# A change to a kernel

A Trainium2 kernel in raw Bass. Each change is traced through the code before it is run; then its result is given, and at the end why.

## The inputs

From the reference program:

~~~python
D_MODEL = 1024
BATCH = 1
SEQ = 512
DEPTH = 2
N_MEM = 256
NORM_EPS = 1e-6
ROPE_THETA = 500000.0
HEAD_DIM = 64
ROT_DIM = HEAD_DIM // 4
BLOCK = 128
LRU_WIDTH = D_MODEL
LRU_HEADS = 4
LRU_HEAD_DIM = LRU_WIDTH // LRU_HEADS
CONV_WIDTH = 4
LRU_C = 8.0
B_HEADS = 8
B_WIDTH = B_HEADS * HEAD_DIM
DILATED_PATTERN = ((128, 1), (512, 4), (2048, 16))
C_HEADS = 16
C_KV_HEADS = 2
C_WINDOW = 128
C_Q_WIDTH = C_HEADS * HEAD_DIM
C_KV_WIDTH = C_KV_HEADS * HEAD_DIM
C_QKV = C_Q_WIDTH + 2 * C_KV_WIDTH
XA_HEADS = 4
XA_HEAD_DIM = 128
XA_WIDTH = XA_HEADS * XA_HEAD_DIM
D_FF = -(-8 * D_MODEL // (3 * 256)) * 256
AB_IN = 2 * LRU_WIDTH + 3 * B_WIDTH
AB_SPLITS = (LRU_WIDTH, 2 * LRU_WIDTH, 2 * LRU_WIDTH + B_WIDTH, 2 * LRU_WIDTH + 2 * B_WIDTH)
AB_OUT = LRU_WIDTH + B_WIDTH
N_EVEN = (DEPTH + 1) // 2
N_ODD = DEPTH // 2
NEG = -1e30
kernel_name = "hybrid_rglru_dilated_swa_sink_block"
~~~

The reference program's inputs, by name, type and shape:

~~~text
x: float32 [1, 512, 1024]
mem: float32 [1, 256, 1024]
mix_norm: float32 [2, 1024]
ab_w_in: float32 [1, 1024, 3584]
lru_conv_w: float32 [1, 4, 1024]
lru_conv_b: float32 [1, 1024]
lru_wa: float32 [1, 4, 256, 256]
lru_ba: float32 [1, 4, 256]
lru_wx: float32 [1, 4, 256, 256]
lru_bx: float32 [1, 4, 256]
lru_lambda: float32 [1, 1024]
ab_w_out: float32 [1, 1536, 1024]
c_w_qkv: float32 [1, 1024, 1280]
c_b_qkv: float32 [1, 1280]
c_sinks: float32 [1, 16]
c_w_out: float32 [1, 1024, 1024]
c_b_out: float32 [1, 1024]
xa_norm: float32 [2, 1024]
xa_mem_norm: float32 [2, 1024]
xa_wq: float32 [2, 1024, 512]
xa_wkv: float32 [2, 1024, 1024]
xa_wo: float32 [2, 512, 1024]
ffn_norm: float32 [2, 1024]
ffn_w_gate_up: float32 [2, 1024, 5632]
ffn_w_down: float32 [2, 2816, 1024]
final_norm: float32 [1024]
~~~

## The kernel

This version passes the check below. Parts that the changes do not touch are left out, as marked.

~~~python
import concourse.bass as bass
from concourse import mybir
from contextlib import ExitStack
F32 = mybir.dt.float32
F32R = mybir.dt.float32r
ALU = mybir.AluOpType
ACT = mybir.ActivationFunctionType
AX = mybir.AxisListType
P = 128
T = 512
D = 1024
DB = D // P
# ... lines 13 to 18 left out
HD = 64
# ... lines 20 to 26 left out
SLOTS = 4
CHUNK = (12, 10)
# ... lines 29 to 65 left out
ROT = HD // 4
# ... lines 67 to 121 left out
def trunk(nc, x, mem, w_in, w_gates, w_out0, w_qkv, w_out1, xa_wq, xa_wkv, xa_wo, w_gate_up, w_down,
          vectors, gains, mask0, mask1, rope_cos, rope_sin, identity, out):
    ctx = ExitStack()
    with ctx:
# ... lines 126 to 144 left out
        w_hi = at("w_hi", [P, SLOTS, 2, 512], F32R, z_wh)
        w_lo = at("w_lo", [P, SLOTS, 2, 512], F32R, z_raw)
# ... lines 147 to 188 left out
        quad_v = at("quad_v", [P, 2, 4, 4, P], F32, z_x)
        quad_v_lo = at("quad_v_lo", [P, 2, 4, 4, P], F32R, z_x)
        copied = {n: at(f"copied_{n}", [P, QHALF], F32, z_mv + 1024 * i) for i, n in enumerate(("c1", "c5", "u2", "u3"))}
        gain = at("gain", [P, D], F32, z_y + 8192)
        row_sq = at("row_sq", [P, 2 * TB, BANK], F32, z_zh)
        y_out = at("y_out", [P, TB, D], F32, z_zl)
        sq = at("sq", [P, 2, T], F32, z_const)
        acc = at("acc", [P, T], F32, z_const + 4096)
        rstd = at("rstd", [P, T], F32, z_const + 6144)
        ident = at("ident", [P, P], F32, z_const + 8192)
        ones_r = at("ones_r", [P, P], F32R, z_const + 8704)
        ones = ones_r[:].bitcast(F32)
        vec = at("vec", [P, NCOL], F32, z_const + 9216)
        z_small = z_const + 9216 + (4 * NCOL + 31) // 32 * 32
        small = at("small", [P, 8 * 8], F32, z_small)
        neg_sinks = at("neg_sinks", [P, C_HEADS], F32, z_small + 32)
        root = at("root", [P, 1], F32, z_small + 4640)
        stat = at("stat", [P, 3, 6, TB], F32, z_small + 256)
        cos_t = at("cos_t", [P, T], F32, z_small + 544)
        sin_t = at("sin_t", [P, T], F32, z_small + 2592)
        rms_tok = at("rms_tok", [P, 2 * TB], F32, z_small + 4672)
        stat0 = at("stat0", [P, 3, 5, 2 * TB], F32, z_small + 4704)
        mem_rstd = at("mem_rstd", [P, M], F32, z_small + 5184)
        rms_q = at("rms_q", [P, 2 * TB], F32, z_small + 6208)
        acc_hi, acc_lo = at("acc_hi", [P, T], F32R, z_const + 6144), at("acc_lo", [P, T], F32R, z_const + 4096)
        assert z_small + 6240 <= nc.sbuf_usable_end, (z_small + 6240, nc.sbuf_usable_end)
        ps = ctx.enter_context(nc.psum_tensor("ps", [P, 8, BANK], F32))
        flat = ps[:, :, :].rearrange("p b n -> p (b n)")
        def bank(group, m):
            return (group % 2) * 4 + m
        def quad_block(q, i, j, lo=False):
            return (quad_raw_lo if lo else quad_raw)[:, 2 * (q % 2) + i - 1, :, P * (j - 1):P * j]
        def kind_full(q, i):
            if i in (1, 2):
                return quad_block(q, i, 1)
            if i == 3:
                return quad_block(q, 2, 2)
            return quad_v[:, q % 2, {5: 0, 6: 1, 7: 2, 4: 3}[i]]
        def kind_lo(q, i):
            if i in (1, 2):
                return quad_block(q, i, 1, True)
            if i == 3:
                return quad_block(q, 2, 2, True)
            return quad_v_lo[:, q % 2, {5: 0, 6: 1, 7: 2, 4: 3}[i]]
        def kind_hi(i):
            return quad_hi[:, KIND_SLOT[i]]
        def runs():
            return [(l, c) for l in (0, 1) for c in (0, 1)]
        AFTER_RUN = {UNIT0[f"down{l}{c}"] + j: (QUAD0[l, c] + QUADS[c], j) for l, c in runs() for j in range(SLOTS)}
        def last_unit_done(eng, l, c):
            if c == 0:
                eng.wait_ge(s_ff, 4 * PLAIN * (l + 1))
            else:
                eng.wait_ge(s_done, TOLD[f"down{l}0"] + DB)
        def slot_left(eng, l, c, slot):
            if slot < SLOTS - 1:
                eng.wait_ge(s_used, UNIT0[f"down{l}{c}"] if slot == 2 else UNIT0[f"down{l}{c}"] - SLOTS + slot + 2)
            else:
                last_unit_done(eng, l, c)
        def sem(name):
            return ctx.enter_context(nc.semaphore(name))
        def v(name, m=0, n=1):
            return vec[:, COL[name] + m:COL[name] + m + n]
        s_ident, s_vec, s_rope, s_mask = [sem(n) for n in ("s_ident", "s_vec", "s_rope", "s_mask")]
        s_x = [sem(f"s_x_quarter{i}") for i in range(QUARTERS)]
        s_x1 = sem("s_x_second_tile")
        s_mem = sem("s_mem")
        s_raw = [sem(f"s_raw{i}") for i in range(SLOTS)]
        s_raw_first = [sem("s_first_raw_left"), sem("s_first_raw_right")]
        s_hi_first = sem("s_first_high_half")
        s_begun = sem("s_weight_begun")
        s_hi = sem("s_weight_hi")
        s_lo = sem("s_weight_lo")
        s_lo_first = sem("s_weight_lo_first_half")
        s_used = sem("s_weight_used")
        s_free = [sem("s_banks_free0"), sem("s_banks_free1")]
        s_done = sem("s_projected_tiles")
# ... lines 266 to 271 stand in the diff
        s_v, s_wh, s_wl = sem("s_weight_sums"), sem("s_quad_weight_hi"), sem("s_quad_weight_lo")
        s_p, s_cp, s_c = sem("s_products"), sem("s_copied"), sem("s_quarters")
        s_q_silu, s_q_prod, s_q_hi = sem("s_quad_silu"), sem("s_quad_prod"), sem("s_quad_f_hi")
        s_h = sem("s_h")
        s_sq = sem("s_sq")
        s_acc = sem("s_acc")
        s_ach, s_acl = sem("s_acc_hi"), sem("s_acc_lo")
        s_zh = sem("s_z_hi")
        s_zl = sem("s_z_lo")
        s_sum = sem("s_sum")
        s_rms = sem("s_rms")
        s_diag = sem("s_token_rstd_diagonal")
        s_tok_sum, s_tok_rms, s_tok = sem("s_token_sum"), sem("s_token_rms"), sem("s_token_rstd")
        s_qk = sem("s_qk_scaled")
        s_rstd = sem("s_rstd")
        s_dve, s_act = sem("s_dve_chain"), sem("s_act_chain")
        s_const = sem("s_const")
        s_xp, s_c0, s_xc = sem("s_x_scaled"), sem("s_conv_first"), sem("s_conv")
        s_xch, s_xcl = sem("s_conv_hi"), sem("s_conv_lo")
        s_y_done, s_y, s_yg = sem("s_y_done"), sem("s_y_scaled"), sem("s_gelu")
        s_sp_e, s_sp = sem("s_exp_lambda"), sem("s_softplus")
        s_gate, s_gx = sem("s_gate_i"), sem("s_gated_input")
        s_at, s_lq, s_ls = sem("s_decay"), sem("s_one_minus_a2"), sem("s_input_scale")
        s_rec, s_rech, s_recl = sem("s_rec"), sem("s_rec_hi"), sem("s_rec_lo")
        s_v0 = sem("s_v0")
        s_qkv1, s_qkv1b, s_q1_done = sem("s_qkv1"), sem("s_qkv1_biased"), sem("s_q1_done")
        s_pack, s_spread = [sem(f"s_pack{i}") for i in range(3)], [sem(f"s_spread{i}") for i in range(3)]
        s_rot = sem("s_packs_rotated")
        s_v1p, s_v1 = sem("s_v1_turned"), sem("s_v1")
        s_ms = sem("s_mem_rms")
        s_mh, s_ml = sem("s_mem_hi"), sem("s_mem_lo")
        s_xh, s_xl = sem("s_cross_hi"), sem("s_cross_lo")
        s_pth = sem("s_prob_turned_hi")
        s_rows, s_fin_o = [sem("s_rows_left"), sem("s_rows_right")], [sem("s_final_left"), sem("s_final_right")]
        s_gained, s_mean = sem("s_left_gained"), sem("s_left_mean")
        s_out = sem("s_out")
        ATTN = {}
        xattn_sems = {"s_" + s: sem(f"s_xattn_{s}")
                      for s in ("scores", "max", "read", "exp", "rden", "prob", "turned", "pt", "head", "o_hi", "o_lo", "filler")}
        for name in ("xattn0", "xattn1"):
            a = dict(name=name, heads=XH, before=XH * int(name[-1]), **xattn_plan(), **xattn_sems)
            a["bank"] = lambda i, g=GROUP0[name]: (i + 4 * (g % 2)) % 8
            a["o_banks"] = [a["bank"](i) for i in (6, 7)]
            a["prob"] = [at(f"prob_{name}{i}", [P, a["width"]], F32, z_zh + 4 * a["width"] * i) for i in range(3)]
            z_turned = z_zh + 12 * a["width"]
            homes = [z_turned, z_turned + 8 * a["t_width"], z_x]
            a["prob_th"] = [at(f"prob_th_{name}{i}", [P, a["t_width"]], F32R, o) for i, o in enumerate(homes)]
            a["prob_tl"] = [at(f"prob_tl_{name}{i}", [P, a["t_width"]], F32R, o + 4 * a["t_width"]) for i, o in enumerate(homes)]
            assert z_turned + 16 * a["t_width"] <= z_raw
            ATTN[name] = a
        mx = dict(name="mixer", before=0, **mixer_plan())
        mx_bank = lambda i, g=GROUP0["mixer"]: (i + 4 * (g % 2)) % 8
        mx["s_banks"], mx["k_banks"] = [mx_bank(0), mx_bank(1)], [mx_bank(2), mx_bank(3)]
        mx["t_banks"], mx["o_banks"] = [mx_bank(4), mx_bank(5)], [mx_bank(6), mx_bank(7)]
        wide = 4 * mx["width"]
        early = [z_fh, z_fh + wide, z_fh + 2 * wide, z_fl]
        mx["prob"] = [at(f"prob_mixer{n}", [P, mx["width"]], F32, o)
                      for n, o in enumerate(early + early[:2] + [z_zh + 4 * wide, z_zh + 5 * wide])]
        early = [z_fl + wide, z_fl + 2 * wide]
        mx["prob_t"] = [at(f"prob_t_mixer{n}", [P, mx["width"]], F32, o)
                        for n, o in enumerate(early + early + [z_zh + wide * i for i in range(4)])]
        assert 3 * wide <= 4 * DB * T and z_zh + 6 * wide <= z_raw
        for s in ("scores", "max", "exp", "rden", "prob", "turned", "pt_dve", "pt_act", "head", "o_hi", "o_lo",
                  "filler", "filled"):
            mx["s_" + s] = sem(f"s_mixer_{s}")
        def wait_copied(eng, n, c):
            if c == 0:
                eng.wait_ge(mx["s_pt_dve"], n + 1)
            else:
                eng.wait_ge(mx["s_pt_act"], 2 * n + c)
        def turns_of(s):
            if 4 <= s < STEPS + 4:
                return [((s - 4) // 3, *divmod(k, 3)) for k in (2 * ((s - 4) % 3), 2 * ((s - 4) % 3) + 1)]
            return []
        def output_of(s):
            return (s - 7) // 3 if 7 <= s < STEPS + 7 and s % 3 == 1 else None
        wn = dict(name="window", before=0, **window_plan())
# ... lines 349 to 368 left out
        def loop(eng, count, body):
            if count == 1:
                body(0)
            elif count > 1:
                with eng.Fori(0, count) as i:
                    body(i)
        def free_needed(group):
            return 4 * (group // 2)
        block = ctx.enter_context(nc.Block())
        @block.sync
        def _(sp):
# ... lines 380 to 383 left out
            def unit(u, parts):
# ... lines 385 to 389 left out
                elif u_static >= SLOTS:
                    sp.wait_ge(s_used, u - SLOTS + 2)
                for lo, hi, src in parts:
                    sp.dma_start(raw[:, u_static % SLOTS, :, lo:hi], src).then_inc(s_raw[u_static % SLOTS], 32 // len(parts))
            def rows(w, r0, col, n=512):
                return w[r0:r0 + 2 * P, bass.ds(col, n)].rearrange("(a p) n -> p a n", p=P)
            def stream(name, w, units, col0=0, first=0, count=None, order=None):
                n = GROUPS[name] if count is None else count
                u0 = UNIT0[name] + first * units
                def body(i):
                    keep = seen[0]
                    for j in range(units):
                        unit(u0 + units * i + j, [(0, 512, rows(w, 2 * P * (order[j] if order else j), (first + i) * 512 + col0))])
                    seen[0] = keep + units
                if units % SLOTS == 0:
                    loop(sp, n, body)
                    seen[0] = u0 + n * units
# ... lines 407 to 409 left out
            def ff(l, c):
# ... lines 411 to 419 left out
                for n in range(QUADS[c]):
                    q = QUAD0[l, c] + n
                    col = f0 + 256 * (n // 2 + (0 if c else PLAIN)) + D_FF * (n % 2)
                    for half in range(2):
# ... lines 424 to 426 left out
                        elif half == 0:
# ... lines 428 to 434 left out
            def keys_rest():
                sp.wait_ge(s_qkv1b, 5)
                for e, r in enumerate((slice(0, HD - ROT), slice(HD + ROT, P))):
                    for half, to in enumerate((slice(0, HD - ROT), slice(HD + ROT, P))):
                        sp.dma_start(k1[to, e, :], k1_in[r, :]).then_inc(s_spread[0], 16)
            def keys_turned():
                sp.wait_ge(s_rot, 3)
                row = 32 * PACKS[0].index(DB)
                for e in range(2):
                    for to in (slice(HD - ROT, HD), slice(HD, HD + ROT)):
# ... lines 445 to 465 left out
            for i in range(Y_UNITS):
                if i == 0:
                    for t in range(4):
                        sp.wait_ge(s_qk, 4 + t + 1)
                        sp.dma_start(pack0[1][32 * t:32 * t + 32, :], k0[HD - ROT:HD + ROT, t, :]).then_inc(s_pack[1], 16)
                if i == 2:
                    sp.wait_ge(s_rot, 2)
                    for t in range(4):
                        sp.dma_start(k0[HD - ROT:HD + ROT, t, :], pack0[1][32 * t:32 * t + 32, :]).then_inc(s_spread[1], 16)
# ... lines 475 to 509 left out
            for t in range(TB):
                for half in range(2):
                    c = slice(half * BANK, (half + 1) * BANK)
                    if (t, half) == (TB - 1, 0):
                        continue
# ... lines 515 to 518 left out
        def _(pool):
            def normalise(a, n):
                pool.wait_ge(a["s_rden"], a["before"] + n + 1)
# ... lines 522 to 544 left out
            def high_part(u, slot, u_static=None):
                if u_static in AFTER_RUN:
                    quads, j = AFTER_RUN[u_static]
                    pool.wait_ge(s_p, DONE[quads - 1, (5, 2, 3, 4)[j]])
                pool.wait_ge(s_raw[slot], (u - slot + SLOTS) * (32 // SLOTS))
                pool.sem_inc(s_begun, 1)
                pool.tensor_scalar(w_hi[:, slot], raw[:, slot], 1.0, 1.0, ALU.mult, ALU.mult).then_inc(s_hi, 1)
            def high(u0, u1):
                while u0 < u1 and (u0 % SLOTS or u0 in AFTER_RUN):
                    high_part(u0, u0 % SLOTS, u0)
                    u0 += 1
                def body(i):
                    for j in range(SLOTS):
                        high_part(i * SLOTS + (u0 + j), j)
                loop(pool, (u1 - u0) // SLOTS, body)
                for u in range(u0 + (u1 - u0) // SLOTS * SLOTS, u1):
                    high_part(u, u % SLOTS)
            first = UNIT0["mixer"]
            for side in range(2):
                c = slice(256 * side, 256 * side + 256)
                pool.wait_ge(s_raw_first[side], 16)
                pool.sem_inc(s_begun, 1)
                pool.tensor_scalar(w_hi[:, 0, 0, c], raw[:, 0, 0, c], 1.0, 1.0, ALU.mult, ALU.mult).then_inc(s_hi_first, 1)
            pool.wait_ge(s_hi, FIRST_UNITS)
            high(FIRST_UNITS, first + 2)
            for s in range(STEPS + 2):
                if s % 3 == 0 and s:
                    normalise_pair(s // 3 - 1, first + s + 2)
                else:
                    high(first + s + 2, first + s + 3)
            at_unit = first + STEPS + 4
            for name in ("xattn0", "xattn1"):
                if name == "xattn1":
                    first = UNIT0["window"]
                    high(at_unit, first + 5)
                    normalise_window(0, 0)
                    high(first + 5, first + 6)
                    normalise_window(0, 1)
                    normalise_window(1, 0)
                    high(first + 6, first + 7)
                    normalise_window(1, 1)
                    high(first + 7, first + 8)
                    normalise_window(2, 0)
                    normalise_window(2, 1)
                    normalise_window(3, 0)
                    high(first + 8, first + 9)
                    normalise_window(3, 1)
                    normalise_window(4, 0)
                    normalise_window(4, 1)
                    normalise_window(5, 0)
                    normalise_window(5, 1)
                    high(first + 9, first + 10)
                    normalise_window(6, 0)
                    normalise_window(6, 1)
                    normalise_window(7, 0)
                    normalise_window(7, 1)
                    at_unit = first + 10
                first = UNIT0[name]
                high(at_unit, first + 4)
                for n in range(XH - 1):
                    normalise(ATTN[name], n)
                high(first + 4, first + 5)
                normalise(ATTN[name], XH - 1)
                high(first + 5, first + 8)
                at_unit = first + 8
                l = int(name[-1])
                for c in range(2):
                    high(at_unit, UNIT0[f"down{l}{c}"])
                    at_unit = UNIT0[f"down{l}{c}"]
            high(at_unit, UNITS)
        @block.tensor
        def _(pe):
            def product(o, half, kk, c0, c1, rhi, rlo, start, stop, unit_starts):
                whi, wlo = w_hi[:, half, kk, c0:c1], w_lo[:, half, kk, c0:c1]
                ins = pe.matmul(o, whi, rhi, start=start, stop=False)
                if unit_starts:
# ... lines 621 to 628 stand in the diff
                        (m, kk) for m in range(4) for kk in range(2)]
                    if j == 0:
                        if g_static >= 2:
# ... lines 632 to 637 stand in the diff
                            before(k)
                        if hook and (j, x_) == (hook_at or (min(2, units - 1), 4)):
                            hook()
                        if (j, x_) in hooks:
                            hooks[j, x_]()
                        hi, lo = rhs(k)
                        ins = product(ps[:, bank(g_static, m), 0:n], half, kk, P * m, P * (m + 1), hi, lo,
                                      k == 0, k == 2 * units - 1, x_ == 0 and not (attention_told and j == 0))
                        if j == units - 1 and kk == 1:
                            ins.then_inc(done, 1)
            def opening():
                for k in range(DB):
                    j, kk = divmod(k, 2)
                    zh, zl = z_hi[:, k, :], z_lo[:, k, :]
                    if k == DB - 1:
                        token_sums()
                    if k == 0:
                        pe.wait_ge(s_hi_first, 1)
                    else:
                        pe.wait_ge(s_hi, j + 1)
                    pe.wait_ge(s_zh, k + 1)
                    for m in range(4):
                        if k == 0 and m == 2:
                            pe.wait_ge(s_hi_first, 2)
                        ins = pe.matmul(ps[:, m, :], w_hi[:, j, kk, P * m:P * (m + 1)], zh, start=k == 0, stop=False)
                        if m == 0 and kk == 0:
                            ins.then_inc(s_used, 1)
                    if k == 0:
                        pe.wait_ge(s_lo_first, 1)
                    else:
                        pe.wait_ge(s_lo, j + 1)
                    for m in range(4):
                        pe.matmul(ps[:, m, :], w_lo[:, j, kk, P * m:P * (m + 1)], zh, start=False, stop=False)
                    pe.wait_ge(s_zl, k + 1)
                    for m in range(4):
                        ins = pe.matmul(ps[:, m, :], w_hi[:, j, kk, P * m:P * (m + 1)], zl, start=False, stop=k == DB - 1)
                        if k == DB - 1:
                            ins.then_inc(s_done, 1)
            def stage(name, units, rhs, done, ready=None, norm=None, first=0):
                g0, u0, ng = GROUP0[name], UNIT0[name], GROUPS[name]
                hook = (lambda: (memory_sum if norm == "mem" else norm_sum)(norm, g0 + 1)) if norm else None
                if norm == "mix0":
                    opening()
                    group(g0 + 1, g0 + 1, u0 + units, u0 + units, units, rhs, done, hooks={
                        (0, 1): token_rows, (0, 4): lambda: pe.wait_ge(s_tok_rms, 1),
                        (0, 6): lambda: pe.wait_ge(s_rms, NORM["mix0"] + 1)})
                    return
                group(g0, g0, u0, u0, units, rhs, done, before=ready, hook=hook, first=first, only=ng == 1,
                      hook_at={"mem": (3, 4), "ffn1": (2, 5)}.get(norm))
                if norm == "mem":
                    pe.wait_ge(s_ms, 8)
                elif norm and ng > 1:
                    pe.wait_ge(s_rms, NORM[norm] + 1)
                rest, at_g, at_u = ng - 1, g0 + 1, u0 + units
                def body(i):
                    for s in range(2):
                        group(at_g + s, at_g + s + 2 * i, at_u + units * s, at_u + units * s + 2 * units * i,
                              units, rhs, done)
                if 2 * units % SLOTS == 0:
                    if rest // 2:
# ... lines 698 to 707 stand in the diff
                                       attention_told=told)
            def norm_sum(norm, g):
                if norm in SPLIT:
                    pe.wait_ge(s_acl, SPLIT[norm] + 1)
                else:
                    pe.wait_ge(s_acc, NORM[norm] + 1)
                pe.wait_ge(s_free[g % 2], free_needed(g))
                if norm[:2] == "xa":
                    for t in range(TB):
                        ins = pe.matmul(ps[:, bank(g, 3), t:t + 1], acc[:, t * P:(t + 1) * P], ones[:, 0:1],
                                        start=True, stop=True)
                    ins.then_inc(s_sum, 1)
                    return
                pe.matmul(ps[:, bank(g, 3), :], ones_r[:], acc_hi[:], start=True, stop=False)
                pe.matmul(ps[:, bank(g, 3), :], ones_r[:], acc_lo[:], start=False, stop=True).then_inc(s_sum, 1)
            g_sum = GROUP0["in_x"] + 1
            def token_sums():
                pe.wait_ge(s_acc, NORM["mix0"] + 1)
                for t in range(TB):
                    ins = pe.matmul(ps[:, bank(g_sum, 2), t:t + 1], acc[:, t * P:(t + 1) * P], ones[:, 0:1],
                                    start=True, stop=True)
                ins.then_inc(s_tok_sum, 1)
            def token_rows():
                pe.wait_ge(s_diag, TB)
                pe.matmul(ps[:, bank(g_sum, 3), :], ones[:], acc[:], start=True, stop=True).then_inc(s_sum, 1)
            def memory_sum(norm, g):
                pe.wait_ge(s_ms, 5)
                pe.wait_ge(s_free[g % 2], free_needed(g))
                pe.matmul(ps[:, bank(g, 2), 0:M], ones[:], mem_rstd[:], start=True, stop=True)
                for t in range(MB):
                    ins = pe.matmul(ps[:, bank(g, 3), t:t + 1], mem_rstd[:, t * P:(t + 1) * P], ones[:, 0:1],
                                    start=True, stop=True)
                ins.then_inc(s_ms, 1)
            def z(k):
                return z_hi[:, k, :], z_lo[:, k, :]
            def f(k):
                return f_hi[:, k, :], f_lo[:, k, :]
            def zf(k):
                return zf_hi[:, k, :], zf_lo[:, k, :]
            def quad_product(l, q, i, o, start):
                first_of_layer = q == QUAD0[l, 0]
                if first_of_layer:
                    pe.wait_ge(s_zql, 7 * l + Z_LOWS.index(i) + 1)
                pe.wait_ge(s_wl, LOW[q, i])
                for k in range(4):
                    whi, wlo = kind_hi(i)[:, k, :], kind_lo(q, i)[:, k, :]
                    zh, zl = zq_hi[:, i - 1, k, :], zq_lo[:, Z_SLOT[i], k, :]
                    pe.matmul(o, whi, zh, start=start and k == 0, stop=False, skip_group_check=True)
                    pe.matmul(o, whi, zl, start=False, stop=False, skip_group_check=True)
                    ins = pe.matmul(o, wlo, zh, start=False, stop=k == 3, skip_group_check=True)
                ins.then_inc(s_p, 1)
            def quads(l, c):
                g0, n_quads = GROUP0[f"quads{l}{c}"], QUADS[c]
                def home(n, i):
                    return ps[:, bank(g0 + n, i), 0:QHALF]
                def first_product(n):
                    pe.wait_ge(s_free[(g0 + n) % 2], free_needed(g0 + n))
                    quad_product(l, QUAD0[l, c] + n, 1, home(n, 0), True)
                first_product(0)
                for n in range(n_quads):
                    q = QUAD0[l, c] + n
                    a, b, d = home(n, 0), home(n, 1), home(n, 2)
                    quad_product(l, q, 5, d, True)
                    if n + 1 < n_quads:
                        quad_product(l, q, 2, b, True)
                        pe.wait_ge(s_cp, COPIED[q, "c1"])
                        quad_product(l, q, 6, a, False)
                        pe.wait_ge(s_cp, COPIED[q, "c5"])
                        quad_product(l, q, 3, d, False)
                        pe.wait_ge(s_cp, COPIED[q, "u2"])
                        quad_product(l, q, 7, a, False)
                        first_product(n + 1)
                    else:
                        pe.wait_ge(s_cp, COPIED[q, "c1"])
                        quad_product(l, q, 6, a, False)
                        quad_product(l, q, 2, b, True)
                        pe.wait_ge(s_cp, COPIED[q, "u2"])
# ... lines 785 to 791 left out
            def attention(a, l, fill, next_unit):
                g = GROUP0[a["name"]]
                pe.wait_ge(s_free[g % 2], free_needed(g))
                def scores(n):
# ... lines 796 to 798 left out
                    if n >= 2:
                        pe.wait_ge(a["s_read"], a["before"] + n - 1)
                    b0 = BANK * (a["bank"](0) + 2 * (n % 2))
                    for i, k0_, nk, c in a["scores"]:
# ... lines 803 to 806 left out
                        if n == 0 and i == 0:
                            ins.then_inc(s_used, 1)
# ... lines 809 to 811 left out
                def turns(n):
                    pe.wait_ge(a["s_prob"], a["before"] + n + 1)
                    if n >= 1:
                        pe.wait_ge(a["s_pt"], 2 * (a["before"] + n))
                    t0 = a["bank"](4) * BANK
                    for src, dst in a["turns"]:
                        ins = pe.transpose(flat[:, t0 + dst:t0 + dst + P], a["prob"][n % 3][:, src:src + P], ident[:])
                        if n == 2 and (src, dst) == a["turns"][0]:
                            ins.then_inc(s_used, 1)
                    ins.then_inc(a["s_turned"], 1)
                def values(n):
                    pe.wait_ge(a["s_pt"], 2 * (a["before"] + n + 1))
                    if n >= 2:
                        pe.wait_ge(a["s_o_lo"], a["before"] + n - 1)
                    for j, src, q0_, nq, start in a["values"]:
                        if n == 0:
                            pe.wait_ge(s_xl, 8 * l + 6 + j + 1)
                        o, c = ps[:, a["o_banks"][n % 2], q0_:q0_ + nq], slice(P * n, P * (n + 1))
# ... lines 830 to 852 left out
            def memory_keys(l, units, halves=(0, 1)):
                a, u0 = (mx, UNIT0["mixer"] + Y_UNITS) if l == 0 else (wn, UNIT0["window"] + Q_UNITS)
                for j in units:
# ... lines 856 to 858 left out
                    for m in [2 * e + i for e in halves for i in range(2)]:
                        o = ps[:, a["k_banks"][m // 2], (m % 2) * M:(m % 2 + 1) * M]
                        for kk in range(2):
                            k = 2 * j + kk
                            mh, ml = mem_hi[l][:, k, :], mem_lo[l][:, k, :]
                            whi, wlo = w_hi[:, half, kk, P * m:P * (m + 1)], w_lo[:, half, kk, P * m:P * (m + 1)]
                            ins = pe.matmul(o, whi, mh, start=k == 0 and m % 2 == 0, stop=False, skip_group_check=True)
                            if m == 0 and kk == 0:
                                ins.then_inc(s_used, 1)
# ... lines 868 to 871 left out
            def memory_values(l, j, tiles=range(MB)):
# ... lines 873 to 876 left out
                for t in tiles:
                    o = ps[:, a["o_banks"][t], :]
                    for kk in range(2):
                        k = 2 * j + kk
                        mh, ml = mem_h[:, k, t * P:(t + 1) * P], mem_l[:, k, t * P:(t + 1) * P]
                        ins = pe.matmul(o, mh, w_hi[:, half, kk, :], start=k == 0, stop=False)
                        if j and t == 0 and kk == 0:
                            ins.then_inc(s_used, 1)
                        pe.matmul(o, mh, w_lo[:, half, kk, :], start=False, stop=False)
                        ins = pe.matmul(o, ml, w_hi[:, half, kk, :], start=False, stop=k == DB - 1)
# ... lines 887 to 895 left out
            for hd in range(LRU_HEADS):
                g, u0 = GROUP0["gates"] + hd, UNIT0["gates"] + hd
                group(g, g, u0, u0, 1, lambda k: f(2 * hd + k), s_done,
                      before=lambda k: pe.wait_ge(s_xcl, 2 * hd + k + 1))
            stage("in_k", 4, z, s_done)
            def values_by_token():
                g, u0 = GROUP0["in_v"], UNIT0["in_v"]
                pe.wait_ge(s_free[g % 2], free_needed(g))
                for j in range(4):
                    pe.wait_ge(s_lo, u0 + j + 1)
                    slot = (u0 + j) % SLOTS
                    for t in range(TB):
                        o = ps[:, bank(g, t), :]
                        for kk in range(2):
                            k = 2 * j + kk
                            zh, zl = z_hi[:, k, t * P:(t + 1) * P], z_lo[:, k, t * P:(t + 1) * P]
                            ins = pe.matmul(o, zh, w_hi[:, slot, kk, :], start=k == 0, stop=False)
                            if t == 0 and kk == 0:
                                ins.then_inc(s_used, 1)
                            pe.matmul(o, zh, w_lo[:, slot, kk, :], start=False, stop=False)
                            ins = pe.matmul(o, zl, w_hi[:, slot, kk, :], start=False, stop=k == DB - 1)
# ... lines 917 to 919 left out
            def mixer_scores(s):
# ... lines 921 to 926 left out
                for i in mx["chunks"][c]:
                    c0 = mx["start"][i] - mx["base"][c]
                    for e in range(2):
                        r = slice(HD * e, HD * e + HD)
# ... lines 931 to 935 left out
            def mixer_turns(p, e, c):
# ... lines 937 to 945 left out
                for x_, (i, j, src) in enumerate(mx["blocks"][c]):
                    ins = pe.transpose(ps[:, mx["t_banks"][k % 2], P * x_:P * (x_ + 1)], mx["prob"][n][:, src:src + P],
                                       ident[:])
                ins.then_inc(mx["s_turned"], 1)
            def mixer_values(p):
# ... lines 951 to 955 left out
                for x_, (i, j, src) in enumerate(blocks):
                    for e in range(2):
                        n = 2 * p + e
                        ins = pe.matmul(ps[HD * e:HD * e + HD, mx["o_banks"][p % 2], P * i:P * (i + 1)],
                                        v0[:, j, HD * n:HD * n + HD], mx["prob_t"][n][:, src:src + P], start=x_ == 0,
                                        stop=x_ == len(blocks) - 1)
                ins.then_inc(mx["s_head"], 1)
            def half_columns(a, u0, i, done, s_taken, taken, tiles=(0, 1)):
                u, t, j = u0 + i, i // 2, i % 2
                pe.wait_ge(s_lo, u + 1)
                for m in tiles:
# ... lines 967 to 972 left out
                    if j:
                        ins.then_inc(done, 1)
# ... lines 975 to 983 left out
            out0_unit = ahead(*out0, told=False)
            pe.wait_ge(s_free[GROUP0["mixer"] % 2], free_needed(GROUP0["mixer"]))
            for s in range(STEPS + 5):
# ... lines 987 to 994 left out
                elif s < STEPS:
# ... lines 996 to 1001 left out
            for l in (0, 1):
                if l:
# ... lines 1004 to 1018 left out
                    def window_scores(p, c):
# ... lines 1020 to 1022 left out
                        x_ = 2 * p + c
                        if x_:
                            pe.wait_ge(wn["s_max"], 2 * x_)
                        for i in wn["chunks"][c]:
                            c0 = wn["start"][i] - wn["base"][c]
                            for e in range(2):
                                r = slice(HD * e, HD * e + HD)
# ... lines 1030 to 1034 left out
                    def window_turns(p, e, c):
# ... lines 1036 to 1043 left out
                        for x_, (i, j, src) in enumerate(wn["blocks"][c]):
                            ins = pe.transpose(ps[:, wn["t_banks"][c], P * x_:P * (x_ + 1)], wn["prob"][n][:, src:src + P],
                                               ident[:])
                        ins.then_inc(wn["s_turned"], 1)
                    def window_values(p):
# ... lines 1049 to 1053 left out
                        for x_, (i, j, src) in enumerate(blocks):
                            for e in range(2):
                                n = 2 * p + e
                                ins = pe.matmul(ps[HD * e:HD * e + HD, wn["o_banks"][p % 2], P * i:P * (i + 1)],
                                                v1[:, j, HD * (p // 4):HD * (p // 4) + HD], wn["prob_t"][n][:, src:src + P],
                                                start=x_ == 0, stop=x_ == len(blocks) - 1)
# ... lines 1060 to 1073 left out
                    out1_unit = ahead(*out1, told=False)
# ... lines 1075 to 1154 left out
                xo = (f"xo{l}", 2, f, s_done, lambda k: pe.wait_ge(ax["s_o_lo"], ax["before"] + k + 1))
# ... lines 1156 to 1171 left out
            def rows_of_unit(half, j, t):
# ... lines 1173 to 1175 left out
                for kk in range(2):
                    k = 2 * j + kk
# ... lines 1178 to 1180 left out
                    whi, wlo = w_hi[:, u % SLOTS, kk, :], w_lo[:, u % SLOTS, kk, :]
                    ins = pe.matmul(o, fh, whi, start=False, stop=False, skip_group_check=True)
                    if t == 0 and kk == 0:
                        ins.then_inc(s_used, 1)
# ... lines 1185 to 1200 left out
        def _(dve):
            chain = Chain(dve, s_dve)
            link = chain.link
            told = [0]
            def low_part(u, u_static):
                slot = u_static % SLOTS
                dve.wait_ge(s_hi, u + 1)
                dve.tensor_tensor(w_lo[:, slot], raw[:, slot], w_hi[:, slot].bitcast(F32), ALU.subtract).then_inc(s_lo, 1)
            def low_to(u1):
                for u in range(told[0], min(u1, UNITS)):
                    low_part(u, u)
                told[0] = max(told[0], min(u1, UNITS))
            def first_low(half):
                dve.wait_ge((s_hi_first, s_hi)[half], (2, 1)[half])
                dve.tensor_tensor(w_lo[:, 0, half], raw[:, 0, half], w_hi[:, 0, half].bitcast(F32),
                                  ALU.subtract).then_inc((s_lo_first, s_lo)[half], 1)
            def residual(norm, done, bias=None, group0=0, norm_next=True, units=(), between=None):
                turn = split_turns(*units) if done else {}
                to_hi, to_lo = (zf_hi, zf_lo) if norm[:3] == "ffn" else (z_hi, z_lo)
                def low(m):
# ... lines 1221 to 1225 left out
                    elif m:
# ... lines 1227 to 1237 left out
                if done:
                    low_to(turn[-1])
                for m in range(DB if done else 0):
                    dve.wait_ge(s_done, TOLD[done] + m + 1)
# ... lines 1242 to 1252 left out
                    low_to(min(turn.get(m, 0), UNITS if norm_next else units[1]))
                    if between and m == 3:
                        between()
                if norm_next:
                    for m in range(DB - 1 if done else 0, DB):
                        low(m)
                        if not done:
# ... lines 1260 to 1262 left out
                    if not done:
# ... lines 1264 to 1268 left out
                if done and norm_next:
# ... lines 1270 to 1283 left out
            def rotate(rows, tmp, tiles):
                r = slice(0, 32 * tiles)
# ... lines 1286 to 1323 left out
            def output(a, tile, k):
                dve.wait_ge(a["s_o_hi"], a["before"] + tile + 1)
                dve.tensor_tensor(f_lo[:, k, :], ps[:, a["o_banks"][tile % 2], :], f_hi[:, k, :].bitcast(F32),
                                  ALU.subtract).then_inc(a["s_o_lo"], 1)
            def attention(a, l):
                u0 = UNIT0[a["name"]]
                def maxima(n):
                    st = stat[:, n % 3]
                    dve.wait_ge(a["s_scores"], a["before"] + n + 1)
# ... lines 1333 to 1337 left out
                def denominator(n):
                    st = stat[:, n % 3]
                    dve.wait_ge(a["s_exp"], a["before"] + n + 1)
                    dve.reciprocal(st[:, 4, 0:TB], st[:, 2, 0:TB]).then_inc(a["s_rden"], 1)
                def turned(n):
                    if n >= 3:
                        dve.wait_ge(a["s_head"], a["before"] + n - 2)
                    for half in range(2):
                        dve.wait_ge(s_pth, 2 * XH * l + 2 * n + half + 1)
                        c, t0 = slice(BANK * half, BANK * (half + 1)), (a["bank"](4) + half) * BANK
# ... lines 1348 to 1378 left out
                dve.wait_ge(a["s_o_lo"], a["before"] + XH)
# ... lines 1380 to 1389 left out
            told[0] = 1
# ... lines 1391 to 1429 left out
            def qk_scaled(x_, name):
                for t in range(4):
                    scaled(x_[:, t, :], GROUP0[name], t, TOLD[name] + t + 1)
# ... lines 1433 to 1486 left out
            def mixer_maxima(s):
# ... lines 1488 to 1490 left out
                for e in range(2):
                    dve.wait_ge(mx["s_scores"], 2 * s + e + 1)
                    for i in mx["chunks"][c]:
                        s0, w, c0 = mx["start"][i], P * (i + 1), mx["start"][i] - mx["base"][c]
                        ins = dve.tensor_tensor_reduce(mx["prob"][2 * p + e][:, s0:s0 + w],
                                                       ps[:, mx["s_banks"][e], c0:c0 + w], m0[:, TB * P - w:TB * P],
                                                       -HD ** -0.5, -NEG, ALU.add, ALU.min,
# ... lines 1498 to 1561 left out
            residual("xa0", "out0", group0=GROUP0["out0"], units=(UNIT0["out0"] + 6, UNIT0["xq0"]))
            for l in (0, 1):
                if l:
                    one_over_rms("mix1")
                    wn_unit = UNIT0["window"]
                    def qkv1(dst, group, m, free=1):
                        scaled(dst, GROUP0[group], m, TOLD[group] + m + 1, free)
# ... lines 1569 to 1576 left out
                    def window_maxima(p, c):
# ... lines 1578 to 1580 left out
                        for e in range(2):
                            n = 2 * p + e
                            dve.wait_ge(wn["s_scores"], 2 * (2 * p + c) + e + 1)
                            for i in wn["chunks"][c]:
                                s0, w, c0 = wn["start"][i], wn["wide"][i], wn["start"][i] - wn["base"][c]
                                ins = dve.tensor_tensor_reduce(wn["prob"][n][:, s0:s0 + w],
                                                               ps[:, wn["s_banks"][e], c0:c0 + w], m1[:, 2 * P - w:2 * P],
                                                               -HD ** -0.5, neg_sinks[:, n:n + 1], ALU.add, ALU.min,
# ... lines 1589 to 1688 left out
                    residual("xa1", "out1", bias="b_out", group0=GROUP0["out1"],
                             units=(UNIT0["out1"] + 4, UNIT0["xq1"]))
                one_over_rms(f"xa{l}")
                attention(ATTN[f"xattn{l}"], l)
                residual(f"ffn{l}", f"xo{l}", group0=GROUP0[f"xo{l}"],
                         units=(UNIT0[f"xo{l}"] + 2, UNIT0[f"up{l}0"]))
# ... lines 1695 to 1738 left out
                def weight_sum(q, i):
# ... lines 1740 to 1744 left out
                    elif i == 2:
# ... lines 1746 to 1748 left out
                    elif i == 3:
# ... lines 1750 to 1768 left out
                def quads(c, rest, later):
# ... lines 1770 to 1792 left out
                    for n in range(n_quads):
# ... lines 1794 to 1801 left out
                        if n == 0:
                            rest()
# ... lines 1804 to 1884 left out
                residual("mix1", f"down{l}0", group0=GROUP0[f"down{l}0"], norm_next=False,
                         units=(down0 + CHUNK[0] // 2, down0 + CHUNK[0]), between=lambda: quad_begin(QUAD0[l, 1]))
                quads(1, lambda: None, lambda: None)
                down0 = UNIT0[f"down{l}1"]
                if l == 0:
                    residual("mix1", "down01", group0=GROUP0["down01"], units=(down0 + CHUNK[1] // 2, down0 + CHUNK[1]))
# ... lines 1891 to 1906 left out
        def _(act):
            def weight_high(u):
                act.wait_ge(s_raw[u % SLOTS], 32 * (u // SLOTS + 1))
                if u == 0:
                    act.activation(w_hi[:, 0, 1], raw[:, 0, 1], ACT.Copy).then_inc(s_hi, 1)
                else:
                    act.activation(w_hi[:, u % SLOTS], raw[:, u % SLOTS], ACT.Copy).then_inc(s_hi, 1)
            def residual(norm):
# ... lines 1915 to 1923 left out
                for m in range(DB):
# ... lines 1925 to 1935 left out
                    elif m:
# ... lines 1937 to 1978 left out
            def output(a, tile, k):
                act.wait_ge(a["s_head"], a["before"] + tile + 1)
                act.activation(f_hi[:, k, :], ps[:, a["o_banks"][tile % 2], :], ACT.Copy).then_inc(a["s_o_hi"], 1)
            def attention(a, l):
                def exps(n):
                    st = stat[:, n % 3]
                    act.wait_ge(a["s_max"], a["before"] + n + 1)
                    if n >= 3:
                        act.wait_ge(a["s_turned"], a["before"] + n - 2)
# ... lines 1988 to 1992 left out
                    act.wait_ge(a["s_exp"], a["before"] + n + 1)
                    act.nop().then_inc(a["s_read"], 1)
                def turned(n):
                    act.wait_ge(a["s_turned"], a["before"] + n + 1)
                    if n >= 3:
                        act.wait_ge(a["s_head"], a["before"] + n - 2)
# ... lines 1999 to 2051 left out
            def qk_gathered(i, x_):
                for t in range(4):
                    act.wait_ge(s_qk, 4 * i + t + 1)
                    act.dma_start(pack0[i][32 * t:32 * t + 32, :], x_[HD - ROT:HD + ROT, t, :]).then_inc(s_pack[i], 16)
            def qk_spread(i, x_):
                act.wait_ge(s_rot, i + 1)
                for t in range(4):
                    act.dma_start(x_[HD - ROT:HD + ROT, t, :], pack0[i][32 * t:32 * t + 32, :]).then_inc(s_spread[i], 16)
# ... lines 2060 to 2133 left out
            for l in (0, 1):
                if l:
                    def bias(t, n, x_):
                        act.wait_ge(s_qkv1, n)
                        act.activation(x_, x_, ACT.Identity, bias=v("b_qkv", t)).then_inc(s_qkv1b, 1)
# ... lines 2139 to 2141 left out
                    def gather(t, biased):
# ... lines 2143 to 2145 left out
                        act.dma_start(pack[g % 2][row:row + 32, :], tile[HD - ROT:HD + ROT, :]).then_inc(s_pack[g], 16)
                    def spread(g):
                        act.wait_ge(s_rot, 2 + g + 1)
                        for t in PACKS[g]:
                            row = slot(t)[1]
                            if t < DB:
                                act.dma_start(q1[HD - ROT:HD + ROT, t, :], pack[g % 2][row:row + 32, :]).then_inc(s_spread[g], 16)
# ... lines 2153 to 2269 left out
                def quads(c, rest, later):
# ... lines 2271 to 2290 left out
                    for n in range(n_quads):
# ... lines 2292 to 2302 left out
                        if n == 0:
                            rest()
# ... lines 2305 to 2364 left out
def tables():
# ... lines 2366 to 2378 left out
    rot = HD // 4
# ... lines 2380 to 2383 left out
    root_hd = np.float32(HD ** 0.5)
    return dict(mask0=mask0 * root_hd, mask1=mask1 * root_hd, rope_cos=cos16.astype(np.float32),
                rope_sin=sin16.astype(np.float32), identity=np.eye(P, dtype=np.float32))
def kernel(**inputs):
# ... lines 2388 to 2393 left out
    side = np.concatenate([np.arange(ROT, HD), np.arange(ROT), np.arange(HD, P)])
# ... lines 2395 to 2417 left out
~~~

## The check

Each version is built for the chip and then run in the instruction-level simulator with its race detector on. The run must end, and the outputs must be finite and agree with the reference within bounds. A version can fail by a data race, a semaphore race, a deadlock, NaN or inf, wrong values, a read of memory that it has not written, or a refusal by the build. The simulator fills memory that was never written with NaN and refuses most reads of bytes that still belong to an earlier tile.

## Change 1, to the kernel above

~~~diff
--- before.py
+++ after.py
@@ -266,6 +266,7 @@
         s_ff = sem("s_ff_tiles")
         s_ff_gate, s_ff_silu, s_ff_up = sem("s_ff_gate"), sem("s_ff_silu"), sem("s_ff_up")
         s_ff_prod, s_ff_hi, s_ff_lo = sem("s_ff_prod"), sem("s_ff_hi"), sem("s_ff_lo")
+        s_half = [sem("s_lower_rows"), sem("s_upper_rows")]
         s_zs = sem("s_z_scaled")
         s_zqh, s_zql = sem("s_quad_z_hi"), sem("s_quad_z_lo")
         s_qraw = [sem(f"s_quad_raw{i}") for i in range(SLOTS)]
@@ -621,8 +622,9 @@
                     ins.then_inc(s_used, 1)
                 pe.matmul(o, whi, rlo, start=False, stop=False)
                 return pe.matmul(o, wlo, rhi, start=False, stop=stop)
+            halves_told = [0]
             def group(g_static, g, u0_static, u0, units, rhs, done, n=T, before=None, hook=None, first=0, last=None,
-                      attention_told=False, only=False, hook_at=None, hooks={}):
+                      attention_told=False, only=False, hook_at=None, hooks={}, split=False):
                 for j in range(first, units if last is None else last):
                     rows_first = before and not (only and j == units - 1)
                     order = [(m, kk) for kk in range(2) for m in range(4)] if rows_first else [
@@ -632,6 +634,31 @@
                             pe.wait_ge(s_free[g_static % 2], 4 * (g_static // 2) + (g - g_static) * 2)
                     pe.wait_ge(s_lo, u0 + j + 1)
                     half = (u0_static + j) % SLOTS
+                    if split and not hook and not hooks and not before:
+                        for x_ in range(4):
+                            if j or x_ >= 2:
+                                pe.wait_ge(s_half[0], halves_told[0] - 1)
+                                pe.wait_ge(s_half[1], halves_told[0] - 1)
+                            told = j < units - 1 or x_ < 2
+                            halves_told[0] += told
+                            for kk in range(2):
+                                k = 2 * j + kk
+                                hi, lo = rhs(k)
+                                for y_ in range(3):
+                                    for e in range(2):
+                                        m = (x_ + 2 * (1 - e)) % 4
+                                        r = slice(HD * e, HD * e + HD)
+                                        w = (w_lo if y_ == 2 else w_hi)[r, half, kk, P * m:P * (m + 1)]
+                                        ins = pe.matmul(ps[:, bank(g_static, m), 0:n], w, (lo if y_ == 1 else hi)[r],
+                                                        start=k == 0 and y_ == 0 and x_ < 2,
+                                                        stop=k == 2 * units - 1 and y_ == 2 and x_ >= 2)
+                                        if x_ == kk == y_ == e == 0 and not (attention_told and j == 0):
+                                            ins.then_inc(s_used, 1)
+                                        if j == units - 1 and kk == 1 and y_ == 2 and (x_ == 3 or (x_ == 2 and e == 0)):
+                                            ins.then_inc(done, 1 + e)
+                                        elif told and kk == 1 and y_ == 2:
+                                            ins.then_inc(s_half[e], 1)
+                        continue
                     for x_, (m, kk) in enumerate(order):
                         k = 2 * j + kk
                         if before and m == 0:
@@ -698,10 +725,10 @@
                         loop(pe, rest // 2, body)
                     if rest % 2:
                         group(at_g + rest - 1, at_g + rest - 1, at_u + units * (rest - 1),
-                              at_u + units * (rest - 1), units, rhs, done)
+                              at_u + units * (rest - 1), units, rhs, done, split=True)
                 else:
                     for s in range(rest):
-                        group(at_g + s, at_g + s, at_u + units * s, at_u + units * s, units, rhs, done)
+                        group(at_g + s, at_g + s, at_u + units * s, at_u + units * s, units, rhs, done, split=True)
             def ahead(name, units, rhs, done, ready, told=True):
                 g0, u0 = GROUP0[name], UNIT0[name]
                 return lambda j: group(g0, g0, u0, u0, units, rhs, done, before=ready, first=j, last=j + 1,
~~~

### Trace

1. The hunks in order.
- Hunk 1 adds two semaphores, `s_half[0]` and `s_half[1]`.
- Hunk 2 adds the static counter `halves_told` and a `split` argument of `group`.
- Hunk 3 adds the split path. Per unit it runs four steps `x_`, each with 12 matmuls of 64 rows, on slot `half` of `w_hi` and `w_lo`, into banks `bank(g_static, 0..3)`. It increments `s_used`, `done` and `s_half[e]`.
- Hunk 4 passes `split=True` for an odd remaining group and for the groups of the `else` branch of `stage`.

2. Bank map, from `m = (x_ + 2 * (1 - e)) % 4`.
- x_=0: e=0 writes bank 2, e=1 writes bank 0.
- x_=1: e=0 writes bank 3, e=1 writes bank 1.
- x_=2: e=0 writes bank 0, e=1 writes bank 2.
- x_=3: e=0 writes bank 1, e=1 writes bank 3.

Each bank gets both row halves, k=64 rows each, two steps apart. Within a step the two row tiles use different banks.

3. Are the sums whole? Per bank, each of the two halves gets hi·hi, hi·lo and lo·hi for each k. `start` needs k == 0, y_ == 0 and x_ < 2. Banks 2 and 0 start at x_=0, and banks 3 and 1 at x_=1, once each. The second half arrives at x_=2 or 3 with start False. With M = 128, all four quadrants have their bits set by the first write, so the rest adds. `stop` falls once per bank, at x_ >= 2. The arithmetic equals the old product.

4. Are the operands legal? `w_hi[r, half, kk, ...]` and `(hi)[r]` both start at partition 0 or 64, which agrees for stationary and moving operands. Output is 512 fp32, one bank. `z(k)` gives a two-dimensional view, so `[r]` selects partitions. The mixer scores use the same `r = slice(HD * e, HD * e + HD)`. The operands close as legal.

5. `s_used`: the old path increments at the first matmul of a unit. The new one does so at `x_ == kk == y_ == e == 0`, once per unit. The SP waits for `u - SLOTS + 2`, so unit u-3 has completed a matmul before slot reuse for u. The TensorE page of the Trainium skill says matmuls start and end in program order, so the last e=1 read of unit u-4 is over. Count and order hold.

6. `done`: for j = units-1, kk=1, y_=2 the increments are x_=2 e=0: +1; x_=3 e=0: +1; x_=3 e=1: +2. The sum is 4, as before. At value 1, bank 0 is complete, and x_=3 does not touch it. At value 2, bank 1 is complete. At 4, banks 2 and 3 are. A waiter for 3 is met at 4. In-order completion keeps the e=0 increment ahead of the e=1 one. Whether an increment of 2 on a matmul is refused cannot be settled here: the overview gives 1 for compute semaphores without a stated refusal by the builder.

7. Now the order of row tiles on one bank. The PSUM page of the Trainium skill says that different row tiles cannot access one PSUM bank at the same time, that software must synchronise them, and that nothing arbitrates. So here each switch of row tile on a bank needs a wait on the earlier tile's completion. The code's tool is `pe.wait_ge(s_half[e], halves_told[0] - 1)`. Let H be the count at a unit's start.

8. First unit, j=0 with units > 1, H=0.
- x_=0: no wait, count becomes 1.
- x_=1: no wait, count 2.
- x_=2: waits 1, so x_=0 is complete. Banks 0 and 2 were last written there. Count 3.
- x_=3: waits 2, so x_=1 is complete. Banks 1 and 3 are safe. Count 4.

The first accesses to the banks at x_=0 and 1 are covered by the `s_free` wait for this group parity.

9. Middle unit, H=4.
- x_=0: waits 3, the previous x_=2 (banks 0 and 2). Count 5.
- x_=1: waits 4, the previous x_=3. Count 6.
- x_=2: waits 5, this x_=0. Count 7.
- x_=3: waits 6, this x_=1. Count 8.

The rule "count minus one" is right as long as every step counts.

10. Last unit, of four, H=12. `told = j < units - 1 or x_ < 2`.
- x_=0: waits 11, count 13.
- x_=1: waits 12, count 14.
- x_=2: waits 13, so x_=0 is complete. `told` is False, so the count stays 14.
- x_=3: waits 14-1 = 13 again.

But x_=1 of this unit raises `s_half[e]` to 14, and that step wrote bank 3 with e=0 and bank 1 with e=1. Step x_=3 writes bank 1 with e=0 and bank 3 with e=1. It would need 14. Does any other line give it? The only waits between are those of x_=2, also 13. The `s_lo` wait stands before the unit. None is found.

11. Is queue order enough? Step x_=2 puts 12 matmuls between the two, and program-order completion makes a real overlap unlikely. Still, the stated requirement for different row tiles is explicit synchronisation, and this pair has none. Step 5's use of completion order concerns SBUF reads and increments, which is another matter than two row tiles in one bank. A detector that asks for a semaphore between row tiles sees bank 1 (e=1 in x_=1, e=0 in x_=3) and bank 3 unordered. One that takes PE order would see nothing.

12. Can the new waits hang? The highest wait in a unit is never above the increments already issued: 13 against 14. In the next split group the first wait is at x_=2, with count 16, for 15, which x_=0 supplies. Every counted step gives one increment to each `s_half[e]`. No cycle results.

13. Can the static counter go wrong in a device loop? The `body` passed to `loop` does not pass `split`, so the split code is emitted only outside it. The counter stays exact.

14. Weighing: sums, slots, `done` and progress hold. The one defect is the wait before x_=3 of the last unit of each split group, one too low, on banks 1 and 3. It is in every split group and on every schedule. The forecast is a data race between row tiles in one PSUM bank, with a remaining chance that PE order is accepted as sufficient.

Verdict before the run: it fails with a data race (chance of passing: 35 in 100).

### Result

The version failed with a data race.

~~~text
PsumBankConflict: PSUM bank conflict (core 0): PE WRITE(ps) and the earlier PE WRITE(ps) both use PSUM bank 1, partitions 0-31, and nothing orders them: the earlier instruction is PE instruction #1481 and engine PE is only synchronized with PE instructions through #1469. PSUM collision: two Tensor Engine matmuls from different row tiles (stationary operands at SBUF partitions 64 and 0, tiling mode 64x128) write the same PSUM bank quadrant (partitions 0-127 and 0-127) without ordering. The PE array runs different row tiles of one tiling mode concurrently; on trn2 this is NRT error 1004 (PSUM_COLLISION) at 4 or more fp32 columns per matmul and silently wrong sums at 1-2 columns.
Prior Instruction I-3098 :  PE Matmult out=[dt.float32@ps_set+512:[[4096, 128], [1, 512]]] in=[dt.float32r@f_hi_55_set+398848:[[6144, 64], [1, 512]], dt.float32r@w_lo_54_set+265856:[[4096, 64], [1, 128]]] start_tensor_calc=False stop_tensor_calc=False tile_size=(64, 128) tile_position=(64, 0)  update:S[s_upper_rows]++1
Current Instruction I-3115 :  PE Matmult wait:S[s_upper_rows]>=21 out=[dt.float32@ps_set+512:[[4096, 128], [1, 512]]] in=[dt.float32r@f_hi_55_set+5120:[[6144, 64], [1, 512]], dt.float32r@w_hi_53_set+3200:[[4096, 64], [1, 128]]] start_tensor_calc=False stop_tensor_calc=False tile_size=(64, 128) tile_position=(0, 0) 
~~~

## Trying a fix

Step 10 found this fault. On bank 1, #1481 (partition 64, `w_lo`, increments `s_upper_rows`) is the `x_ == 1` write; I-3115 (partition 0, `w_hi`) opens `x_ == 3`. Its wait for 21 must be 22: #1469 is 12 matmuls early.

~~~diff
--- before.py
+++ after.py
@@ -638,6 +638,7 @@
                         for x_ in range(4):
                             if j or x_ >= 2:
-                                pe.wait_ge(s_half[0], halves_told[0] - 1)
-                                pe.wait_ge(s_half[1], halves_told[0] - 1)
+                                behind = 0 if j == units - 1 and x_ == 3 else 1
+                                pe.wait_ge(s_half[0], halves_told[0] - behind)
+                                pe.wait_ge(s_half[1], halves_told[0] - behind)
                             told = j < units - 1 or x_ < 2
                             halves_told[0] += told
~~~

In the last unit, `x_ == 3` now waits for the count that `x_ == 1` supplies on both semaphores, which orders banks 1 and 3; every other wait stays. The new value never exceeds the increments already issued, so no hang follows, also with one unit. What remains is a fault hidden behind the first: the increment of 2 on `done`, or the slot reuse told only by the lower row tile. Completion in program order speaks for both, so a pass is likely. Chance of passing: 85 in 100.

The patched version passed the check.

The pass confirms that the corrected count orders `x_ == 3` after `x_ == 1` in the last unit of each split group, that the builder accepts the increment of 2 on `done`, and that the check finds no fault in the slot reuse; the patched version was not run on a chip. The patch cures the fault and keeps the whole split. It gives up only the freedom of `x_ == 3` to start before `x_ == 1` has completed, which the banks require.

## Why change 1 failed

The deciding rule stands in the message and in the PSUM page of the Trainium skill: different row tiles need software synchronisation on one bank. Before the change, each product in `group` used all 128 rows, so consecutive writes to a bank came from one row tile and queue order was enough. The failing version was not run on a chip. The TensorE page has matmuls start and end in program order, so an actual overlap is unsettled.

The trace in hindsight. Step 10 decided it: the repeated wait at x_=3, one short. Its 13 against 14 is the four-unit case; the reported group gives 21 against 22 by the same rule. The result settles the doubt of step 11: the check does not accept PE queue order between different row tiles of one tiling mode that write the same PSUM bank quadrant. The pass also settles step 6, since the `done` increment of 2 stands unchanged in the patched version. The remark in step 11 that real overlap is unlikely stays a guess.

To carry over. When matmuls are split into row tiles that take turns on PSUM banks, recompute each wait that follows a step without an increment: a "count minus one" wait then names a step too early.
